# A change to a kernel

A Trainium2 kernel in raw Bass. Each change is traced through the code before it is run; then its result is given, and at the end why.

## The inputs

From the reference program:

~~~python
D_MODEL = 1024
BATCH = 1
SEQ = 512
DEPTH = 2
GRID_W = 64
Q_BLOCK = 128
N_BRANCHES = 4
BRANCH_WIDTH = 256
A_Q_HEADS = 4
A_KV_HEADS = 2
A_HEAD_DIM = 64
ROPE_THETA = 10000.0
SSM_HEADS = 4
SSM_HEAD_DIM = 64
SSM_GROUPS = 2
SSM_STATE = 128
SSM_CONV = 5
SSM_CHUNK = 128
DIFF_HEADS = 4
DIFF_QK_DIM = 32
DIFF_V_DIM = 64
REL_BUCKETS = 32
REL_MAX_DIST = 128
SGU_GROUPS = 4
SGU_GROUP_DIM = 64
SGU_CHUNK = 128
N_EXPERTS = 16
EC_CAPACITY = 2
D_FF_EXPERT = 1024
PLE_DIM = 256
EPS = 1e-6
IN_SIZES = (
    A_Q_HEADS * A_HEAD_DIM, A_KV_HEADS * A_HEAD_DIM, A_KV_HEADS * A_HEAD_DIM,
    SSM_HEADS * SSM_HEAD_DIM, SSM_HEADS * SSM_HEAD_DIM,
    SSM_GROUPS * SSM_STATE, SSM_GROUPS * SSM_STATE, SSM_HEADS, SSM_HEADS,
    DIFF_HEADS * 2 * DIFF_QK_DIM, DIFF_HEADS * 2 * DIFF_QK_DIM, DIFF_HEADS * DIFF_V_DIM,
    2 * SGU_GROUPS * SGU_GROUP_DIM,
)
IN_WIDTH = sum(IN_SIZES)
CONV_CH = SSM_HEADS * SSM_HEAD_DIM + 2 * SSM_GROUPS * SSM_STATE
N_MIXERS = 2
def setup_inputs(seed=0):
    out = dict(first_inputs(seed))
    for name, value in second_inputs(seed + 1).items():
        if name != "x":
            out[name + "_2"] = value
    return out
def setup_inputs(seed=0):
    import zlib
    import numpy as np
    out = dict(_drawn_inputs(seed))
    spreads = {}
    factors = {'g_qnorm': 6.839, 'g_knorm': 6.635, 'd_skip': 2.954, 'g_ple': 3.607, 'ffn_conv_b_2': 2.77}
    for name, (base, spread) in spreads.items():
        noise = np.random.default_rng([zlib.crc32(name.encode()), seed]).standard_normal(out[name].shape)
        drawn = base * np.exp(spread * noise) if base else spread * noise
        out[name] = __import__('jax').numpy.asarray(drawn.astype(out[name].dtype))
    for name, factor in factors.items():
        out[name] = (out[name] * factor).astype(out[name].dtype)
    return out
~~~

## The kernel

This version passes the check below. Parts that the changes do not touch are left out, as marked.

~~~python
import math
from contextlib import ExitStack, contextmanager
import concourse.bass as bass
import numpy as np
from concourse import mybir
F32 = mybir.dt.float32
F32R = mybir.dt.float32r
ALU = mybir.AluOpType
ACT = mybir.ActivationFunctionType
AXX = mybir.AxisListType.X
P = 128
S = 512
D = 1024
TB = S // P
KT = D // P
# ... lines 16 to 18 left out
REL_W = 1024
# ... lines 20 to 36 left out
class Signal:
    def __init__(self, nc, ctx, name):
        self.sem = ctx.enter_context(nc.semaphore(name))
        self.base = 0
        self.made = 0
    def inc(self):
        self.made += 1
        return self.sem, 1
# ... lines 45 to 47 left out
    def ge(self, n):
        return self.sem, self.base + n
    def own(self):
        return self.sem, self.made
class Order:
    def __init__(self, eng, done):
        self.eng, self.done = eng, done
# ... lines 55 to 57 left out
class Signals:
    def __init__(self, nc, ctx):
        self.nc, self.ctx, self.all, self.free = nc, ctx, {}, []
# ... lines 61 to 80 left out
class Tile:
    def __init__(self, srcs, groups, needs=None, pre_act=None, pre_dve=None):
        self.srcs, self.groups, self.needs, self.pre_act, self.pre_dve = srcs, groups, needs, pre_act, pre_dve
        self.elems = elements(srcs)
class Group:
    def __init__(self, steps, n, act=None, dve=None):
        self.steps, self.n, self.act, self.dve, self.needs = steps, n, act, dve, None
class Ring:
    def __init__(self, v, ctx, size, raw_slots, at=None):
        nc, sig = v.nc, v.sig
        def sb(name, i, dt):
            if at is None:
                return ctx.enter_context(nc.sbuf_tensor(v.name(f"{name}{i}"), [P, size], dt))
            n = {"w_raw": 0, "w_hi": raw_slots, "w_lo": raw_slots + 2}[name] + i
            return nc.alloc_sbuf_tensor_at(v.name(f"{name}{i}"), [P, size], dt, offset=at + n * size * 4)
        self.RAW = raw_slots
        self.raw = [sb("w_raw", i, F32) for i in range(raw_slots)]
        self.w_hi, self.w_lo = [sb("w_hi", i, F32R) for i in range(2)], [sb("w_lo", i, F32R) for i in range(2)]
        self.loaded = [sig(f"w_loaded{i}") for i in range(raw_slots)]
        self.hi_made, self.lo_made = sig("w_hi_made"), sig("w_lo_made")
        self.hi_start, self.lo_start = self.hi_made.made, self.lo_made.made
        self.tiles, self.due, self.elems, self.summed = 0, {}, {}, {}
        self.highs = self.rests = 0
    def hi_ready(self, n):
        return self.hi_made.sem, self.hi_start + n + 1
    def lo_ready(self, n):
        return self.lo_made.sem, self.lo_start + n + 1
    def load(self, sp, n, srcs):
# ... lines 109 to 113 left out
        for at, src in srcs:
            k, c = src.shape[1:]
            sp.dma_start(self.raw[n % self.RAW][:, at:at + k * c].rearrange("p (k c) -> p k c", k=k), src).then_inc(*s.dma())
        self.due[n], self.elems[n] = s.made, elements(srcs)
    def high(self, act, n):
# ... lines 119 to 121 left out
        act.wait_ge(self.loaded[n % self.RAW].sem, self.due[n])
        if n >= 2:
            act.wait_ge(*self.summed[n - 2])
        e = self.elems[n]
        act.activation(self.w_hi[n % 2][:, 0:e], self.raw[n % self.RAW][:, 0:e], ACT.Copy).then_inc(*self.hi_made.inc())
    def rest(self, dve, n):
        if n < self.rests:
            return
        self.rests = n + 1
        dve.wait_ge(*self.hi_ready(n))
        e = self.elems[n]
# ... lines 133 to 139 stand in the diff
        self.n0 = self.ring.tiles
        self.ring.tiles += len(tiles)
        self.first, self.flat = [], []
        for t in tiles:
            self.first.append(len(self.flat))
            self.flat += t.groups
        self.first.append(len(self.flat))
        summed = sig("group_summed")
        for n in range(len(tiles)):
            self.ring.summed[self.n0 + n] = summed.sem, summed.base + self.first[n + 1]
# ... lines 150 to 156 stand in the diff
        self.act_n, self.dve_n = [], []
        a = d = 0
        for g in self.flat:
            a += g.act is not None
            d += g.dve is not None
# ... lines 162 to 172 left out
    def first_high(self, act):
        self.ring.high(act, self.n0)
    def first_rest(self, dve):
        self.ring.rest(dve, self.n0)
    def run(self, pool=None, after_load=None, side=None, lead=None, tail=None, following=()):
        v, tiles, first, flat, ring, n0 = self.v, self.tiles, self.first, self.flat, self.ring, self.n0
# ... lines 179 to 184 stand in the diff
                of_w = isinstance(st[0], int)
                if of_w:
                    st = hi[:, st[0]:st[0] + st[1]], lo[:, st[0]:st[0] + st[1]]
                if isinstance(mv[0], int):
                    mv = hi[:, mv[0]:mv[0] + mv[1]], lo[:, mv[0]:mv[0] + mv[1]]
                yield st, mv, of_w
        with nc.Block() as block:
# ... lines 192 to 208 left out
            def _(act):
# ... lines 210 to 213 left out
                for n, t in enumerate(tiles):
# ... lines 215 to 220 left out
                    for i, g in enumerate(t.groups):
                        if g.act:
                            act.wait_ge(*summed.ge(first[n] + i + 1))
                            g.act(act, self.bank[first[n] + i]).then_inc(*act_took.inc())
# ... lines 225 to 231 left out
            def _(dve):
# ... lines 233 to 235 left out
                ring.rest(dve, n0)
                for n, t in enumerate(tiles):
                    if lead and n == lead.tile:
                        lead.dve_main(dve)
                    late = n == count - 1 and len(t.groups) > 4
                    if (n + 1 < count or following) and not late:
# ... lines 242 to 247 stand in the diff
                            dve.wait_ge(*summed.ge(k + 1))
                            if act_n[k]:
                                dve.wait_ge(*act_took.ge(act_n[k]))
# ... lines 251 to 256 stand in the diff
                            ring.rest(dve, n0 + n + 1)
            def bank_free(pe, k):
                b = self.before[k]
                if b is not None:
                    if act_n[b]:
# ... lines 262 to 269 stand in the diff
                last = []
                for kt in range(KT):
                    pe.wait_ge(*lead.hi_done.ge(kt + 1))
                    for out, steps in groups:
# ... lines 274 to 279 stand in the diff
                        st, mv, of_w = steps[kt]
                        ins = pe.matmul(out, st[not of_w], mv[of_w], start=False, stop=(kt == KT - 1))
                        if kt == KT - 1:
                            last.append(ins)
                for i, ins in enumerate(last):
                    ins.then_inc(*summed.inc())
            @block.tensor
            def _(pe):
                if lead:
                    lead.pe_start(pe)
                for n, t in enumerate(tiles):
                    if lead and n == lead.tile:
                        lead.pe_before_tile(pe)
# ... lines 293 to 300 stand in the diff
                            if tail:
                                tail.tail_pe(pe, k)
                        continue
                    for i, g in enumerate(t.groups):
                        k = first[n] + i
                        bank_free(pe, k)
# ... lines 307 to 315 left out
                        last.then_inc(*summed.inc())
                        if side:
                            side.pe(pe, k)
                        if lead and n < lead.tile:
                            lead.pe_during(pe, i)
                        if tail:
# ... lines 322 to 328 stand in the diff
        self.v, self.gains, self.sq, self.bank = v, gains, sq, v.ps[7]
        self.squares, self.gathered, self.summed, self.rms, self.rstd, self.rows, self.scaled, self.hi_done, self.lo_done = (
            sig(n) for n in Norm.SIGNALS)
        self.squares_before, self.gathered_before = self.squares.made, self.gathered.made
        self.kt_of = {}
        if dense:
            took = v.sig("dve_took")
            self.kt_of = {k: kt for kt, k in enumerate(groups)}
            self.adds = [(took.sem, took.base + dense.dve_n[k]) for k in groups]
    SIGNALS = ("x_squares", "squares_gathered", "squares_summed", "rms_ready", "rstd_ready", "rstd_rows", "h_scaled", "norm_hi", "norm_lo")
    def added(self, kt):
        return self.adds[kt]
    def squared(self, n):
        return self.squares.sem, self.squares_before + n
    def gathered_to(self, n):
        return self.gathered.sem, self.gathered_before + n
    def square(self, act, kt):
        act.wait_ge(*self.added(kt))
        act.activation(self.sq[:, kt, :], self.v.x[:, kt, :], ACT.Square).then_inc(*self.squares.inc())
    def gather_squares(self, eng):
        for kt in range(1, 6):
# ... lines 350 to 352 left out
            eng.tensor_tensor(self.sq[:, 0, :], self.sq[:, 0, :], self.sq[:, kt, :], ALU.add).then_inc(*self.gathered.inc())
    def sums(self, pe):
        pe.wait_ge(*self.gathered_to(5))
        for n, kt in enumerate((0, 6, 7)):
            if n:
                pe.wait_ge(*self.squared(kt + 1))
            for tb in range(TB):
                last = pe.matmul(self.bank[:, tb:tb + 1], self.sq[:, kt, tb * P:(tb + 1) * P], self.v.ones[:, 0:1], start=(n == 0 and tb == 0), stop=(n == 2 and tb == TB - 1))
        last.then_inc(*self.summed.inc())
    def root_table(self, act):
        act.activation(self.v.unused[:], self.v.ones[:, 0:TB], ACT.Sqrt)
    def root(self, act):
        act.wait_ge(*self.summed.ge(1))
        act.activation(self.v.rms[:], self.bank[:, 0:TB], ACT.Sqrt, scale=1.0 / D, bias=self.v.eps[:, 0:1]).then_inc(*self.rms.inc())
    def reciprocal(self, dve):
        dve.wait_ge(*self.rms.ge(1))
        dve.reciprocal(self.v.rstd[:], self.v.rms[:]).then_inc(*self.rstd.inc())
    def spread_to(self, pe, bank, per_token):
        for tb in range(TB):
            last = pe.matmul(bank[:, tb * P:(tb + 1) * P], per_token[:, tb:tb + 1].to_broadcast([P, P]), self.v.ident[:], start=True, stop=True)
        last.then_inc(*self.rows.inc())
    def spread(self, pe):
        pe.wait_ge(*self.rstd.ge(1))
        self.spread_to(pe, self.bank, self.v.rstd)
    def scale(self, dve):
        v = self.v
        dve.wait_ge(*self.rows.ge(1))
        for kt in range(KT):
            dve.scalar_tensor_tensor(out=v.h_plain[:, kt, :], in0=v.x[:, kt, :], scalar=self.gains[:, kt:kt + 1], in1=self.bank[:],
                                     op0=ALU.mult, op1=ALU.mult).then_inc(*self.scaled.inc())
    def low(self, dve):
        v = self.v
        for kt in range(KT):
            dve.wait_ge(*self.hi_done.ge(kt + 1))
            dve.tensor_tensor(v.h_lo[:, kt, :], v.h_plain[:, kt, :], v.h_hi[:, kt, :].bitcast(F32), ALU.subtract).then_inc(*self.lo_done.inc())
    def tail_act(self, act, k):
        kt = self.kt_of.get(k)
        if kt is not None and kt < KT - 1:
            self.square(act, kt)
        elif kt == KT - 1:
# ... lines 393 to 398 stand in the diff
        pass
    def pe_start(self, pe):
        pass
    def act_start(self, act):
        self.square(act, KT - 1)
        self.root(act)
    def dve_start(self, dve):
        self.reciprocal(dve)
    def pe_before_tile(self, pe):
        self.sums(pe)
        self.spread(pe)
    def act_main(self, act):
        v = self.v
        for kt in range(KT):
            act.wait_ge(*self.scaled.ge(kt + 1))
            act.activation(v.h_hi[:, kt, :], v.h_plain[:, kt, :], ACT.Copy).then_inc(*self.hi_done.inc())
# ... lines 415 to 420 stand in the diff
        self.gained = v.sig("router_gained")
    def gain_router(self, dve):
        v = self.v
        dve.tensor_tensor(v.w_router[:], v.w_router[:], self.gains.unsqueeze(2).to_broadcast([P, KT, 16]), ALU.mult).then_inc(*self.gained.inc())
# ... lines 425 to 430 left out
    def tail_pe(self, pe, k):
        kt = self.kt_of.get(k)
        if kt == 1:
            pe.wait_ge(*self.gained.ge(1))
        if kt:
            pe.wait_ge(*self.added(kt - 1))
            self.logits(pe, kt - 1)
    def gather_squares(self, eng):
        for kt in range(1, 7):
# ... lines 440 to 442 left out
            eng.tensor_tensor(self.sq[:, 0, :], self.sq[:, 0, :], self.sq[:, kt, :], ALU.add).then_inc(*self.gathered.inc())
    def sums(self, pe):
        for n, kt in enumerate((0, 7)):
            pe.wait_ge(*(self.squared(kt + 1) if n else self.gathered_to(6)))
            for tb in range(TB):
                last = pe.matmul(self.bank[:, tb:tb + 1], self.sq[:, kt, tb * P:(tb + 1) * P], self.v.ones[:, 0:1], start=(n == 0 and tb == 0), stop=(n == 1 and tb == TB - 1))
        last.then_inc(*self.summed.inc())
class StartNorm(Norm):
    def added(self, kt):
        return self.loaded[kt // 2]
    def gather_squares(self, dve):
        for kt in range(1, KT):
# ... lines 455 to 458 left out
    def sums(self, pe):
        pe.wait_ge(*self.gathered_to(KT - 1))
        for tb in range(TB):
            last = pe.matmul(self.bank[:, tb:tb + 1], self.sq[:, 0, tb * P:(tb + 1) * P], self.v.ones[:, 0:1], start=(tb == 0), stop=(tb == TB - 1))
        last.then_inc(*self.summed.inc())
    def act_start(self, act):
        pass
    def dve_start(self, dve):
        pass
    def pe_before_tile(self, pe):
        self.spread_to(pe, self.bank, self.v.rstd)
    def act_main(self, act):
        v = self.v
        super().act_main(act)
        for i in range(2):
            act.activation(v.rel_wide[:, i * S:(i + 1) * S], v.ps[3 + i][:], ACT.Copy).then_inc(*v.sig("rel_copied").inc())
class DoubleNorm(Norm):
    def __init__(self, v, turn, gains, sq, dense, groups):
        super().__init__(v, turn, gains, sq, dense, groups)
        self.second_sum, self.x_gained, self.pair_order = v.sig("second_sum"), v.sig("x_gained"), v.sig("double_norm_order")
# ... lines 479 to 485 left out
        kt = self.kt_of.get(k)
# ... lines 487 to 492 left out
    def act_start(self, act):
        v = self.v
        self.square(act, KT - 1)
        act.wait_ge(*self.summed.ge(1))
        act.activation(v.rms[:], self.sum_of(0), ACT.Sqrt, scale=1.0 / D, bias=v.eps[:, 0:1]).then_inc(*self.rms.inc())
        act.wait_ge(*self.second_sum.ge(1))
        act.activation(v.rms2[:], v.rstd2[:], ACT.Sqrt, scale=1.0 / D, bias=v.eps[:, 0:1]).then_inc(*self.rms.inc())
    def dve_start(self, dve):
        v = self.v
        order = Order(dve, self.pair_order)
        dve.wait_ge(*self.rms.ge(1))
        order(dve.reciprocal(v.rstd[:], v.rms[:]))
        order(dve.tensor_tensor(v.rstd2[:], v.rstd[:], v.rstd[:], ALU.mult))
        dve.tensor_tensor(v.rstd2[:], v.rstd2[:], self.sum_of(1), ALU.mult).then_inc(*self.second_sum.inc())
        dve.wait_ge(*self.rms.ge(2))
        order(dve.reciprocal(v.rstd2[:], v.rms2[:]))
        dve.tensor_tensor(v.rstd2[:], v.rstd2[:], v.rstd[:], ALU.mult).then_inc(*self.rstd.inc())
    def pe_before_tile(self, pe):
        self.part(pe, KT - 1).then_inc(*self.summed.inc())
        pe.wait_ge(*self.rstd.ge(1))
        self.spread_to(pe, self.bank, self.v.rstd2)
        self.spread_to(pe, self.v.ps[6], self.v.rstd)
# ... lines 515 to 517 left out
        for kt in kts:
# ... lines 519 to 521 left out
    nc, sig = v.nc, v.sig
# ... lines 523 to 544 left out
def h_slices(v, kt, c0=0, n=S):
# ... lines 546 to 558 left out
def out_tiles(v, w, a_hi, a_lo, kts=KT, needs=None):
    tiles = []
    for c in range(D // 256):
        groups = [Group([((kt * 256 + b * P, P), (a_hi[:, kt, :], a_lo[:, kt, :])) for kt in range(kts)], S, None, add_to_x(v, 2 * c + b)) for b in range(2)]
        tiles.append(Tile([(0, w_rows(w, c * 256, 256, kt=kts))], groups, needs=needs if c == 0 else None))
    return tiles
def k_part_tile(v, w, g, halves, needs):
    groups = [Group([((b * D + kt * P, P), halves[b]) for b in range(2)], S, None, add_to_x(v, kt)) for kt in range(KT)]
    return Tile([(0, w_rows(w, 0, D, k0=g * 256, kt=2))], groups, needs=needs)
class SmallValues:
    def __init__(self, v, layer):
        self.v, self.layer = v, slice(layer, layer + 1)
        self.cols_loaded, self.prods, self.exps = v.sig("cols_loaded"), v.sig("lambda_sums"), v.sig("lambda_exps")
# ... lines 572 to 579 left out
        tiles[2].pre_dve, tiles[3].pre_act, tiles[4].pre_dve = self.dve_sums, self.act, self.dve_lambda
# ... lines 581 to 597 left out
        at = COLS["conv_w"][0]
# ... lines 599 to 605 left out
def start_stage(v, norm, x_loaded):
    nc, sig = v.nc, v.sig
    W, K = REL_W, 1024
    v.rel_scratch = nc.dram_tensor("rel_scratch", [4, P * W], F32, kind="Internal").ap()
    def place(name, shape, at):
        return nc.alloc_sbuf_tensor_at(name, shape, F32, offset=v.layer_base + at)
    v.rel_wide, onehot, table = place("rel_wide", [P, W], 84 * K), place("bucket_onehot", [32, W], 64 * K), place("rel_table", [32, P], 68 * K)
    tables, loaded, early, made = sig("rel_tables_loaded"), sig("constants_loaded"), sig("norm_constants_loaded"), sig("rel_made")
    gain_squares = sig("gain_squares")
    with nc.Block() as block:
        @block.sync
        def _(sp):
            for i in range(4):
                sp.dma_start(v.x[:, 2 * i:2 * i + 2, :], v.io["x_t"].rearrange("(k p) t -> p k t", p=P)[:, 2 * i:2 * i + 2, :]).then_inc(*x_loaded[i].dma())
            first, second = mixer_first(v)
# ... lines 621 to 656 left out
class MixerWork:
# ... lines 658 to 663 left out
    def __init__(self, v):
        nc, sig = v.nc, v.sig
        K = 1024
        def place(name, shape, at, dt=F32):
            return nc.alloc_sbuf_tensor_at(v.name(name), shape, dt, offset=v.layer_base + at)
        self.v, self.sig = v, sig
# ... lines 670 to 699 left out
        self.sq = [place("squares0", [P, S], 6 * K), place("squares1", [P, S], z_at), place("squares2", [P, S], z_at + 2 * K)]
        self.pair_sq = [self.sq[0], self.kf]
        self.x_tok, self.b_tok = place("x_tok", [P, TB, 256], e_at), place("b_tok", [P, TB, 256], e_at + 4 * K)
        at = e_at + 8 * K
# ... lines 704 to 706 left out
        self.steps = [place(f"decay_steps{i}", [P, TB, P], at + 12 * K + 2 * K * i) for i in range(2)]
# ... lines 708 to 761 left out
        for j, at in enumerate(self.SSM):
# ... lines 763 to 765 left out
        for j, at in enumerate(self.SSM):
# ... lines 767 to 814 left out
        for k, at in enumerate(self.CONV):
# ... lines 816 to 822 left out
        for j, at in enumerate(self.SSM):
# ... lines 824 to 840 left out
        for u, (at, norm, _, _, _) in enumerate(self.DIFF):
            if at == slot:
                self.diff_maxima(dve, u)
        for u, (at, norm, _, _, _) in enumerate(self.DIFF):
            if norm == slot:
                self.diff_normalise(dve, u)
        for u, (at, norm, _, _, out) in enumerate(self.GQA):
# ... lines 848 to 872 left out
        for j, at in enumerate(self.SSM):
            if slot == at + 6:
                self.ssm_off(dve, j)
        for j, at in enumerate(self.SSM):
# ... lines 877 to 880 left out
        for j, at in enumerate(self.SSM):
# ... lines 882 to 888 left out
        sig = self.sig
# ... lines 890 to 909 left out
        summed, logs, rstd = (self.sig(name + s) for s in ("_summed", "_logs", "_rstd"))
# ... lines 911 to 1235 left out
        at = 4 * d + 2 * g
# ... lines 1237 to 1369 left out
def mixer(v, lead, turn):
    nc, sig, layer = v.nc, v.sig, v.layer
# ... lines 1372 to 1395 left out
    tiles = [features(CU, [gelu_to(m.uv[:, b, :]) for b in range(2)]), features(CV, [gelu_to(m.uv[:, 2 + b, :]) for b in range(2)]),
             features(CDQ, [scaled_query(b) for b in range(2)]), features(CDK, [copy_to(m.dk[:, b, :]) for b in range(2)]),
             Tile([(0, w_rows(w_in, CDV, 256))], [tokens_out(v, tb, 256, 256, copy_to(m.dval[:, tb, :])) for tb in range(TB)]),
             features(CQ, [copy_to(m.q[:, b, :]) for b in range(2)]),
             Tile([(0, w_rows(w_in, CKV, 256))], [features_out(v, 0, 256, copy_to(m.kf[:]))] + [
                 Group([(h_slices(v, kt, tb * P, P), (kt * 256 + P, P)) for kt in range(KT)], P, copy_to(m.val[:, tb, :])) for tb in range(TB)])]
# ... lines 1402 to 1404 left out
    tiles.append(features(CZ, [(z_tanh(b), z_gate(b)) for b in range(2)]))
# ... lines 1406 to 1432 left out
    def side_loads(sp, n):
# ... lines 1434 to 1450 left out
        first = n - (len(tiles) - 3)
# ... lines 1452 to 1459 left out
    dense = Dense(v, None, tiles, banks=v.ps[0:2], ring=v.ring)
    m.dense = dense
    tiles[-4].needs = sig("dve_took").ge(gate_adds)
    for t, n in ((12, 3), (20, 2), (28, 0), (36, 1)):
        tiles[t].groups[1].needs = {3: sig("sgu_lo"), 2: sig("diff_lo"), 0: sig("gqa_taken"), 1: sig("y_lo")}[n].ge(2)
    after = RouterNorm(v, turn, v.gain("g_moe"), v.h_plain, dense, range(len(dense.flat) - KT, len(dense.flat)))
    tiles[6].pre_dve = after.gain_router
    dense.run(after_load=side_loads, side=m, pool=m.pool, lead=lead, tail=after)
    return loads, after
def expert_ring(v):
    nc = v.nc
    size = 4 * D * 4
    K = 1024
# ... lines 1473 to 1475 left out
class ExpertLoads:
    NT, RING, EARLY = 12, 9, 4
    def __init__(self, v):
        self.v, self.ring = v, expert_ring(v)
        self.landed, self.first_landed = v.expert_landed, v.expert_first_landed
        self.first_tile = None
# ... lines 1482 to 1495 left out
def moe(v, loads, norm, small):
    nc, sig = v.nc, v.sig
# ... lines 1498 to 1501 left out
    ctx = ExitStack()
# ... lines 1503 to 1506 left out
    with ctx:
        def sb(name, shape, dt=F32):
            return ctx.enter_context(nc.sbuf_tensor(v.name(name), shape, dt))
# ... lines 1510 to 1546 left out
        with nc.Block() as block:
# ... lines 1548 to 1601 left out
            def vector_pair(dve, i):
# ... lines 1603 to 1606 left out
                for h in range(2):
                    dve.wait_ge(*at(g_act, i, h + 1))
                    dve.wait_ge(*(at(front, i, 2) if h == 0 else at(used, i, 8)))
                    rows = in_blocks(act_sb[:, h, :])
# ... lines 1611 to 1658 left out
            def tensor_router(pe):
                def turn(n):
# ... lines 1661 to 1793 left out
        small.added = lambda kt: at(sc_taken, NP - 1, kt + 1)
        small.scatter = lambda pe: tensor_scatter(pe, NP - 1, range(8))
        small.add = lambda dve: vector_add(dve, NP - 1)
    sig.stage_end()
class PleStart(Norm):
    tile = 1
    def __init__(self, v, turn):
        super().__init__(v, turn, v.gain("g_ple"), v.h_plain)
        nc, K = v.nc, 1024
        def place(name, shape, at, dt=F32):
            return nc.alloc_sbuf_tensor_at(v.name(name), shape, dt, offset=v.layer_base + at * K)
        self.p_t, self.p_hi, self.p_lo = place("p_t", [P, 2, S], 4), place("p_hi", [P, 2, S], 8, F32R), place("p_lo", [P, 2, S], 12, F32R)
        self.loaded, self.p_high = v.sig("p_loaded"), v.sig("p_hi_made")
        w_ple = v.io["w_ple"][v.layer, :, :].rearrange("a k n -> (a k) n")
        self.first = [[(0, w_rows(w_ple, 0, D, kt=2))]]
    def added(self, kt):
        raise NotImplementedError
# ... lines 1811 to 1831 left out
    def pe_before_tile(self, pe):
        pass
    def act_start(self, act):
        for kt in range(KT):
            self.square(act, kt)
        self.root_table(act)
# ... lines 1838 to 1840 left out
    def dve_start(self, dve):
        self.add(dve)
# ... lines 1843 to 1854 left out
def ple(v, lead, turn, following, next_norm):
    nc, sig, layer = v.nc, v.sig, v.layer
    def place(name, shape, at):
        return nc.alloc_sbuf_tensor_at(v.name(name), shape, F32, offset=v.layer_base + at * 1024)
    products, sq = place("p_products", [P, KT, S], 16), place("ple_squares", [P, KT, S], 50)
# ... lines 1860 to 1867 left out
    tiles = [Tile(lead.first[0], [Group([((kc * D + kt * P, P), (lead.p_hi[:, kc, :], lead.p_lo[:, kc, :])) for kc in range(2)], S, copy_to(products[:, kt, :]))
                                  for kt in range(KT)])]
# ... lines 1870 to 1872 left out
    dense = Dense(v, None, tiles, banks=v.ps[0:7], ring=v.ring)
    after = next_norm(sq, dense, range(KT, 2 * KT))
    loads = late_values(v)
    if v.next_small:
        v.next_small.wire(tiles)
        loads = v.next_small.load_at
    dense.run(lead=lead, tail=after, following=following, after_load=loads)
# ... lines 1880 to 1886 stand in the diff
    c = v.col2
    w_up, w_down = v.io["ffn_w_up_2"][layer], v.io["ffn_w_down_2"][layer]
    with ExitStack() as ctx:
        def sb(name, dt=F32):
            return ctx.enter_context(nc.sbuf_tensor(v.name(name), [P, S], dt))
# ... lines 1892 to 1896 left out
        steps = FB // 2
# ... lines 1898 to 1907 left out
        for s in range(steps):
# ... lines 1909 to 1925 left out
            def pre_act(act, s=s, i=i):
# ... lines 1927 to 1929 left out
                for b in range(2):
                    act.activation(y_hi[i][b][:], vacc[i][b][:], ACT.Copy).then_inc(*hi_done.inc())
            def pre_dve(dve, s=s, i=i):
                for b in range(2):
                    dve.wait_ge(*hi_done.ge(2 * s + b + 1))
                    dve.tensor_tensor(y_lo[i][b][:], vacc[i][b][:], y_hi[i][b][:].bitcast(F32), ALU.subtract).then_inc(*lo_done.inc())
            downs.append(k_part_tile(v, w_down, s, [(y_hi[i][b][:], y_lo[i][b][:]) for b in range(2)], (lo_done.sem, lo_done.base + 2 * s + 2)))
# ... lines 1937 to 1953 left out
            group += 8 if kind == "d" else 2
        tiles = [{"g": gates, "v": vals, "d": downs}[kind][s] for kind, s in order]
        for n, (kind, s) in enumerate(order):
# ... lines 1957 to 1963 stand in the diff
    def __init__(self, v, ctx, dense_done):
        nc, sig = v.nc, v.sig
        def sb(name, shape, dt=F32):
            return ctx.enter_context(nc.sbuf_tensor(v.name(name), shape, dt))
# ... lines 1968 to 1972 left out
        self.rows = [self.all_rows[:, 4 * i:4 * i + 4, :] for i in two]
# ... lines 1974 to 2053 left out
    def turn(self, pe, u):
# ... lines 2055 to 2061 left out
    def copies(self, act, u):
# ... lines 2063 to 2065 left out
        for j in range(2):
            act.wait_ge(*self.probs_turned.ge(2 * u + j + 1))
            act.activation(self.turned[u % 2][j][:, 0:nk, :], self.t_ps[j][:, 0:nk * P].rearrange("p (k q) -> p k q", q=P), ACT.Copy).then_inc(*self.copied.inc())
# ... lines 2069 to 2081 left out
    def take_high(self, act, u):
        act.wait_ge(*self.pv_done.ge(u + 1))
        act.activation(self.o_hi[:, u // 4, :], self.o_ps[:], ACT.Copy).then_inc(*self.hi_taken.inc())
    def take_low(self, dve, u):
        n = u // 4
        dve.wait_ge(*self.hi_taken.ge(n + 1))
# ... lines 2088 to 2094 stand in the diff
    c = v.col2
    scratch = nc.dram_tensor("forget_scratch", [H, S], F32, kind="Internal").ap()
    with ExitStack() as ctx:
        tiles = []
        a = ForgettingAttention(v, ctx, lambda n: dense.act_done(n))
        t = [ctx.enter_context(nc.sbuf_tensor(v.name(f"f_tmp{i}"), [H, S], F32)) for i in range(3)]
# ... lines 2101 to 2117 left out
        def forget_sums(dve):
            dve.wait_ge(*dense.act_done(1))
# ... lines 2120 to 2140 left out
        def gain(kts, more=None):
            def rows(dve):
# ... lines 2143 to 2146 left out
        tiles[1].pre_act, tiles[1].pre_dve = constants_r, gain(range(0, 4))
        tiles[2].pre_act, tiles[2].pre_dve = forget_logs, gain(range(4, 8), forget_sums)
        tiles[3].needs, tiles[4].needs = lead.x_gained.ge(8), constants.ge(2)
        for g in range(4):
            tiles.append(k_part_tile(v, w_out, g, [(a.o_hi[:, 2 * g + b, :], a.o_lo[:, 2 * g + b, :]) for b in range(2)], a.lo_taken.ge(2 * g + 2)))
        def forget_rows(sp, n):
# ... lines 2153 to 2157 left out
            if n >= 4 and (n - 4) % 3 == 0 and g < 4:
                if g >= 2:
                    sp.wait_ge(*a.maxed.ge(16 * (g - 1)))
                for i in range(4):
# ... lines 2162 to 2168 stand in the diff
    C, NCH = 64, 8
    def __init__(self, v, ctx, dense_done):
        nc, sig = v.nc, v.sig
        def sb(name, shape, dt=F32):
            return ctx.enter_context(nc.sbuf_tensor(v.name(name), shape, dt))
# ... lines 2174 to 2194 left out
    def steps(self, slot):
# ... lines 2196 to 2252 left out
    def sums(self, dve, g):
        for i in range(2):
            h = 2 * g + i
            b = self.b_sum[:, i, :]
            dve.wait_ge(*self.log_ok.ge(h + 1))
            self.order(dve, dve.tensor_tensor_scan(b, self.v.chunk_mask[:], b, 0.0, ALU.mult, ALU.add))
            bv = b.rearrange("p (n c) -> p n c", c=self.C)
            if g >= 1:
                dve.wait_ge(*self.kt_ok.ge(h - 1))
            dve.tensor_tensor(self.eend[i][:].rearrange("p (n c) -> p n c", c=self.C), bv[:, :, self.C - 1:self.C].to_broadcast([P, self.NCH, self.C]),
                              bv, ALU.subtract).then_inc(*self.b_ok.inc())
            self.order(dve, dve.tensor_scalar(self.f[:, i, :], self.f[:, i, :], -1.0, 1.0, ALU.mult, ALU.add))
# ... lines 2265 to 2273 left out
    def operands(self, dve, g):
        for i in range(2):
            h = 2 * g + i
            dve.wait_ge(*self.e_ok.ge(3 * h + 3))
            self.order(dve, dve.tensor_copy(self.decay[:, i, :], self.eb[i][:].rearrange("p (n c) -> p n c", c=self.C)[:, :, self.C - 1]))
            dve.tensor_tensor(self.enb[i][:], self.enb[i][:], self.f[:, i, :], ALU.mult)
            dve.tensor_tensor(self.eend[i][:], self.eend[i][:], self.f[:, i, :], ALU.mult)
            dve.scalar_tensor_tensor(out=self.eb[i][:], in0=self.eb[i][:], scalar=0.5, in1=self.q[:, i, :], op0=ALU.mult, op1=ALU.mult).then_inc(*self.ops_ok.inc())
# ... lines 2282 to 2349 left out
    def take_out(self, act, h):
# ... lines 2351 to 2355 left out
        act.activation(self.o[:, i, :], self.o_ps[:], ACT.Copy).then_inc(*self.oc_ok.inc())
# ... lines 2357 to 2359 left out
    def roots(self, act, g):
        for h in (2 * g, 2 * g + 1):
            act.wait_ge(*self.sum_ok.ge(h + 1))
            act.activation(self.rs[h % 2][:], (self.kt_ps, self.a_ps)[h % 2][:], ACT.Ln, scale=1.0 / P, bias=self.v.eps[:, 0:1]).then_inc(*self.ln_ok.inc())
        for h in (2 * g, 2 * g + 1):
            act.wait_ge(*self.ln_ok.ge(h + 1))
            act.activation(self.rs[h % 2][:], self.rs[h % 2][:], ACT.Exp, scale=-0.5).then_inc(*self.rstd_ok.inc())
    def scale(self, dve, h):
# ... lines 2368 to 2371 left out
        dve.tensor_tensor(o, o, self.gate[g % 2][:, i, :], ALU.mult).then_inc(*self.scaled.inc())
    def take_high(self, act, h):
        act.wait_ge(*self.scaled.ge(h + 1))
        act.activation(self.o_hi[:, h, :], self.o[:, h % 2, :], ACT.Copy).then_inc(*self.hi_taken.inc())
    def take_low(self, dve, h):
        dve.wait_ge(*self.hi_taken.ge(h + 1))
# ... lines 2378 to 2384 stand in the diff
    with ExitStack() as ctx:
        r = GatedRecurrence(v, ctx, lambda n: dense.dve_done(n) if n % 4 != 2 else dense.act_done(n))
        lb = r.lb
# ... lines 2388 to 2392 left out
        def bounds_dve(dve):
            v.order(dve.tensor_tensor(lb[:, 2, :], c("lb0"), c("lb1"), ALU.max))
            v.order(dve.tensor_tensor(lb[:, 0, :], c("lb0"), lb[:, 2, :], ALU.subtract))
            dve.tensor_tensor(lb[:, 1, :], c("lb1"), lb[:, 2, :], ALU.subtract).then_inc(*lbs.inc())
# ... lines 2397 to 2419 left out
        tiles = []
        for g in range(4):
            done = r.ops_ok.ge(2 * g) if g >= 1 else None
            gated = r.scaled.ge(2 * g - 2) if g >= 2 else None
            tiles.append(Tile([(0, w_rows(w, g * 256, 256))], [features_out(v, i * P, 256, tanh_to(r.q, g, i, done), times_one_more(r.q, i)) for i in range(2)]))
            tiles.append(Tile([(0, w_rows(w, D + g * 256, 256))], [features_out(v, i * P, 256, tanh_to(r.f, g, i, done), forget(2 * g + i)) for i in range(2)]))
            tiles.append(Tile([(0, w_rows(w, 2 * D + g * 256, 256))], [tokens_out(v, tb, 256, 256, inputs_to(g, tb)) for tb in range(TB)]))
            tiles.append(Tile([(0, w_rows(w, 3 * D + g * 256, 256))], [
                features_out(v, i * P, 256, tanh_to(r.gate[g % 2], g, i, gated), times_one_more(r.gate[g % 2], i)) for i in range(2)]))
# ... lines 2429 to 2436 stand in the diff
    v = Env()
    v.nc, v.io, v.out = nc, io, out
    names = {}
    def name(n):
        names[n] = names.get(n, 0) + 1
        return f"{n}_{names[n]}"
    v.name = name
    ctx = ExitStack()
    with ctx:
        v.sig = Signals(nc, ctx)
        def sb(n, shape, dt=F32):
            return ctx.enter_context(nc.sbuf_tensor(n, shape, dt))
        v.ps = [ctx.enter_context(nc.psum_tensor(f"bank{i}", [P, S], F32)) for i in range(8)]
# ... lines 2450 to 2455 left out
        v.h_plain = nc.alloc_sbuf_tensor_at("h_plain", [P, KT, S], F32, offset=v.h_base + 16 * D)
        v.ring_base = aligned(nc.sbuf_base)
        v.ring = Ring(v, ctx, 8 * 256, 2)
# ... lines 2459 to 2462 left out
        v.gains, v.ones_gain, v.gain_pair = sb("gains", [P, 88]), sb("ones_gain_squares", [P, KT, 2]), sb("gain_pair", [P, KT])
# ... lines 2464 to 2469 left out
        for turn in range(2):
# ... lines 2471 to 2476 left out
        first = ExitStack()
        with first:
            def sb1(n, shape):
                return first.enter_context(nc.sbuf_tensor(n, shape, F32))
# ... lines 2481 to 2492 left out
            for layer in range(DEPTH):
                v.layer = slice(layer, layer + 1)
                if layer == 0:
                    v.small_values = SmallValues(v, 0)
                    with v.sig.part():
                        x_loaded = [v.sig(f"x_loaded{i}") for i in range(4)]
                        lead = StartNorm(v, 0, v.gain("g_mix"), v.h_plain)
                        lead.loaded = [(s.sem, s.made + 16) for s in x_loaded]
# ... lines 2501 to 2504 left out
                with v.sig.part():
# ... lines 2506 to 2509 left out
                    if last:
                        lead = ple(v, lead, 0, fox_first(v), lambda sq, dense, groups: DoubleNorm(v, 0, v.gain_pair, sq, dense, groups))
                    else:
                        now, v.layer = v.layer, slice(layer + 1, layer + 2)
                        following, next_gain, v.layer = mixer_first(v), v.gain("g_mix"), now
                        lead = ple(v, lead, 1, following, lambda sq, dense, groups: Norm(v, 1, next_gain, sq, dense, groups))
        assert late_base == aligned(nc.sbuf_base)
# ... lines 2517 to 2526 stand in the diff
    t = np.arange(S)
    f32 = np.float32
# ... lines 2529 to 2569 left out
        at, wd = COLS[n]
# ... lines 2571 to 2591 left out
        at, wd = COLS2[n]
# ... lines 2593 to 2613 left out
~~~

## The check

Each version is built for the chip and then run in the instruction-level simulator with its race detector on. The run must end, and the outputs must be finite and agree with the reference within bounds. A version can fail by a data race, a semaphore race, a deadlock, NaN or inf, wrong values, a read of memory that it has not written, or a refusal by the build. The simulator fills memory that was never written with NaN and refuses most reads of bytes that still belong to an earlier tile.

## Change 1, to the kernel above

~~~diff
--- before.py
+++ after.py
@@ -133,7 +133,7 @@
         dve.tensor_tensor(self.w_lo[n % 2][:, 0:e], self.raw[n % self.RAW][:, 0:e], self.w_hi[n % 2][:, 0:e].bitcast(F32),
                           ALU.subtract).then_inc(*self.lo_made.inc())
 class Dense:
-    def __init__(self, v, ctx, tiles, raw_slots=3, banks=None, at=None, ring=None):
+    def __init__(self, v, ctx, tiles, raw_slots=3, banks=None, at=None, ring=None, first_banks=()):
         self.v, self.tiles = v, tiles
         sig = v.sig
         self.ring = ring or Ring(v, ctx, max(t.elems for t in tiles), raw_slots, at)
@@ -150,7 +150,7 @@
         banks = banks or v.ps
         self.bank, self.before, last_in = [], [], {}
         for k in range(len(self.flat)):
-            bank = banks[k % len(banks)]
+            bank = first_banks[k] if k < len(first_banks) else banks[(k - len(first_banks)) % len(banks)]
             self.bank.append(bank)
             self.before.append(last_in.get(id(bank)))
             last_in[id(bank)] = k
@@ -179,6 +179,9 @@
         act_n, dve_n, count = self.act_n, self.dve_n, len(self.tiles)
         nc, sig = v.nc, v.sig
         summed, act_took, dve_took = sig("group_summed"), sig("act_took"), sig("dve_took")
+        raw = lead is not None and lead.raw
+        if raw:
+            lead.follow(self)
         def operands(n, g):
             hi, lo = ring.w_hi[(n0 + n) % 2], ring.w_lo[(n0 + n) % 2]
             for st, mv in g.steps:
@@ -242,6 +245,8 @@
                         ring.rest(dve, n0 + n + 1)
                     if t.pre_dve:
                         t.pre_dve(dve)
+                    if raw and n == lead.tile:
+                        ring.rest(dve, n0 + n + 2)
                     for i, g in enumerate(t.groups):
                         if g.dve:
                             k = first[n] + i
@@ -251,6 +256,8 @@
                             g.dve(dve, self.bank[k]).then_inc(*dve_took.inc())
                         if side:
                             side.dve(dve, first[n] + i)
+                        if tail:
+                            tail.tail_dve(dve, first[n] + i)
                         if lead and n < lead.tile:
                             lead.dve_during(dve, i)
                         if late and following and i == 1:
@@ -262,8 +269,28 @@
                         pe.wait_ge(*act_took.ge(act_n[b]))
                     if dve_n[b]:
                         pe.wait_ge(*dve_took.ge(dve_n[b]))
-            def first_tile_by_rows(pe):
+            def raw_tile_by_rows(pe):
                 n = lead.tile
+                groups = [(self.bank[first[n] + i][:, 0:g.n], list(operands(n, g))) for i, g in enumerate(tiles[n].groups)]
+                for i in range(len(groups)):
+                    bank_free(pe, first[n] + i)
+                for kt in range(KT):
+                    pe.wait_ge(*lead.raw_high_to(kt + 1))
+                    for out, steps in groups:
+                        w_hi, w_lo = steps[kt][0]
+                        pe.matmul(out, w_hi, lead.raw_hi[:, kt, :], start=(kt == 0), stop=False)
+                        pe.matmul(out, w_lo, lead.raw_hi[:, kt, :], start=False, stop=False)
+                    if kt == 1:
+                        lead.sums(pe)
+                    if kt == 3:
+                        lead.spread(pe)
+                for kt in range(KT):
+                    pe.wait_ge(*lead.raw_rest_to(kt + 1))
+                    for out, steps in groups:
+                        last = pe.matmul(out, steps[kt][0][0], lead.raw_lo[:, kt, :], start=False, stop=(kt == KT - 1))
+                        if kt == KT - 1:
+                            last.then_inc(*lead.raw_summed.inc())
+            def first_tile_by_rows(pe, n):
                 groups = [(self.bank[first[n] + i][:, 0:g.n], list(operands(n, g))) for i, g in enumerate(tiles[n].groups)]
                 for i in range(len(groups)):
                     bank_free(pe, first[n] + i)
@@ -274,6 +301,8 @@
                         st, mv, of_w = steps[kt]
                         pe.matmul(out, st[0], mv[0], start=(kt == 0), stop=False)
                         pe.matmul(out, st[of_w], mv[not of_w], start=False, stop=False)
+                if raw:
+                    pe.wait_ge(*summed.ge(first[n]))
                 for kt in range(KT):
                     pe.wait_ge(*lead.lo_done.ge(kt + 1))
                     for out, steps in groups:
@@ -293,8 +322,11 @@
                     pe.wait_ge(*ring.lo_ready(n0 + n))
                     if t.needs:
                         pe.wait_ge(*t.needs)
-                    if lead and n == lead.tile:
-                        first_tile_by_rows(pe)
+                    if lead and n in ((lead.tile, lead.tile + 1) if raw else (lead.tile,)):
+                        if raw and n == lead.tile:
+                            raw_tile_by_rows(pe)
+                        else:
+                            first_tile_by_rows(pe, n)
                         for k in range(first[n], first[n + 1]):
                             if side:
                                 side.pe(pe, k)
@@ -322,7 +354,7 @@
                             tail.tail_pe(pe, k)
         sig.stage_end()
 class Norm:
-    tile = 0
+    tile, raw = 0, False
     def __init__(self, v, turn, gains, sq, dense=None, groups=None):
         def sig(name):
             return v.sig(f"{name}{turn}")
@@ -393,6 +425,8 @@
             self.root_table(act)
     def tail_pe(self, pe, k):
         pass
+    def tail_dve(self, dve, k):
+        pass
     def tail_pool(self, pool):
         self.gather_squares(pool)
     def pool_start(self, pool):
@@ -415,6 +449,70 @@
     def dve_main(self, dve):
         self.scale(dve)
         self.low(dve)
+class RawNorm(Norm):
+    raw = True
+    def __init__(self, v, turn, gains, sq, dense, groups, at, rows_at):
+        super().__init__(v, turn, gains, sq, dense, groups)
+        self.raw_hi, self.raw_lo = (v.nc.alloc_sbuf_tensor_at(v.name(n), [P, KT, S], F32R, offset=at + 16 * 1024 * i) for i, n in enumerate(("raw_hi", "raw_lo")))
+        self.rows_kept = v.nc.alloc_sbuf_tensor_at(v.name("rstd_rows_kept"), [P, S], F32, offset=rows_at)
+        self.raw_high_done, self.raw_rest_done, self.raw_summed, self.rows_copied = (v.sig(n) for n in RawNorm.RAW_SIGNALS)
+        self.raw_before = self.raw_high_done.made, self.raw_rest_done.made
+    RAW_SIGNALS = ("raw_high", "raw_rest", "raw_summed", "rstd_rows_copied")
+    def follow(self, dense):
+        self.ring, self.next, self.raw_groups = dense.ring, dense.n0 + 1, [dense.bank[k][:, 0:g.n] for k, g in enumerate(dense.tiles[0].groups)]
+    def raw_high_to(self, n):
+        return self.raw_high_done.sem, self.raw_before[0] + n
+    def raw_rest_to(self, n):
+        return self.raw_rest_done.sem, self.raw_before[1] + n
+    def raw_high(self, act, kt):
+        act.wait_ge(*self.added(kt))
+        act.activation(self.raw_hi[:, kt, :], self.v.x[:, kt, :], ACT.Copy, scale=self.gains[:, kt:kt + 1]).then_inc(*self.raw_high_done.inc())
+    def raw_rest(self, dve, kt):
+        dve.wait_ge(*self.raw_high_to(kt + 1))
+        dve.scalar_tensor_tensor(out=self.raw_lo[:, kt, :], in0=self.v.x[:, kt, :], scalar=self.gains[:, kt:kt + 1], in1=self.raw_hi[:, kt, :].bitcast(F32),
+                                 op0=ALU.mult, op1=ALU.subtract).then_inc(*self.raw_rest_done.inc())
+    def tail_act(self, act, k):
+        kt = self.kt_of.get(k)
+        if kt is not None and kt < KT - 1:
+            self.square(act, kt)
+            self.raw_high(act, kt)
+        elif kt == KT - 1:
+            self.root_table(act)
+    def tail_dve(self, dve, k):
+        kt = self.kt_of.get(k)
+        if kt is not None and 4 <= kt < KT - 1:
+            self.raw_rest(dve, kt - 4)
+    def act_start(self, act):
+        self.square(act, KT - 1)
+        self.raw_high(act, KT - 1)
+        self.root(act)
+    def dve_start(self, dve):
+        for kt in range(3, KT - 1):
+            self.raw_rest(dve, kt)
+        self.reciprocal(dve)
+        self.raw_rest(dve, KT - 1)
+    def pe_before_tile(self, pe):
+        pass
+    def act_main(self, act):
+        act.wait_ge(*self.rows.ge(1))
+        act.activation(self.rows_kept[:], self.bank[:], ACT.Copy).then_inc(*self.rows_copied.inc())
+        super().act_main(act)
+    def scale_row(self, dve, kt):
+        v = self.v
+        dve.scalar_tensor_tensor(out=v.h_plain[:, kt, :], in0=v.x[:, kt, :], scalar=self.gains[:, kt:kt + 1], in1=self.rows_kept[:],
+                                 op0=ALU.mult, op1=ALU.mult).then_inc(*self.scaled.inc())
+    def dve_main(self, dve):
+        dve.wait_ge(*self.rows_copied.ge(1))
+        for kt in range(KT):
+            if kt == 2:
+                self.ring.rest(dve, self.next)
+            self.scale_row(dve, kt)
+        self.scale_sums(dve)
+        self.low(dve)
+    def scale_sums(self, dve):
+        for i, out in enumerate(self.raw_groups):
+            dve.wait_ge(*self.raw_summed.ge(i + 1))
+            dve.tensor_tensor(out, out, self.rows_kept[:], ALU.mult).then_inc(*self.v.sig("group_summed").inc())
 class RouterNorm(Norm):
     def __init__(self, v, turn, gains, sq, dense, groups):
         super().__init__(v, turn, gains, sq, dense, groups)
@@ -1880,7 +1978,7 @@
     return after
 def ffn_first(v, layer):
     return [[(0, w_rows(v.io["ffn_w_up_2"][layer], at, 256))] for at in (0, 22 * P)]
-def ffn(v, layer, lead, following, next_gain, turn):
+def ffn(v, layer, lead, following, next_norm):
     nc, sig = v.nc, v.sig
     FB = 22
     F = FB * P
@@ -1957,7 +2055,7 @@
             if kind == "d":
                 tiles[n - 1].pre_act, tiles[n - 1].pre_dve = hooks[s]
         dense = Dense(v, None, tiles, banks=v.ps[0:7], ring=v.ring)
-        after = Norm(v, turn, next_gain, v.h_plain, dense, range(len(dense.flat) - KT, len(dense.flat)))
+        after = next_norm(v.h_plain, dense, range(len(dense.flat) - KT, len(dense.flat)))
         dense.run(lead=lead, tail=after, following=following)
         return after
 class ForgettingAttention:
@@ -2088,7 +2186,7 @@
         dve.tensor_tensor(self.o_lo[:, n, :], self.o_ps[:], self.o_hi[:, n, :].bitcast(F32), ALU.subtract).then_inc(*self.lo_taken.inc())
 def fox_first(v):
     return [[(0, w_rows(v.io["att_w_in_2"][0], D, 256))], [(0, w_rows(v.io["w_forget"], 0, P))]]
-def fox(v, lead, following, next_gain, turn):
+def fox(v, lead, following, next_norm):
     nc, sig = v.nc, v.sig
     w, w_out = v.io["att_w_in_2"][0], v.io["att_w_out_2"][0]
     H = 16
@@ -2162,7 +2260,7 @@
                     h = 4 * g + i
                     sp.dma_start(a.rows[g % 2][:, i, :], scratch[h:h + 1, :].to_broadcast([P, S])).then_inc(*a.rows_in.dma())
         dense = Dense(v, None, tiles, banks=v.ps[0:3], ring=v.ring)
-        after = Norm(v, turn, next_gain, v.h_plain, dense, range(len(dense.flat) - KT, len(dense.flat)))
+        after = next_norm(v.h_plain, dense, range(len(dense.flat) - KT, len(dense.flat)))
         dense.run(after_load=forget_rows, side=a, lead=lead, tail=after, following=following)
         return after
 class GatedRecurrence:
@@ -2378,7 +2476,7 @@
         dve.tensor_tensor(self.o_lo[:, h, :], self.o[:, h % 2, :], self.o_hi[:, h, :].bitcast(F32), ALU.subtract).then_inc(*self.lo_taken.inc())
 def hgrn_first(v):
     return [[(0, w_rows(v.io["hgrn_w_in_2"][0], at, 256))] for at in (0, D)]
-def hgrn(v, lead, following, next_gain, turn):
+def hgrn(v, lead, following, next_norm):
     nc, sig = v.nc, v.sig
     w, w_out = v.io["hgrn_w_in_2"][0], v.io["hgrn_w_out_2"][0]
     c = v.col2
@@ -2429,8 +2527,8 @@
         for g in range(4):
             tiles.append(k_part_tile(v, w_out, g, [(r.o_hi[:, 2 * g + b, :], r.o_lo[:, 2 * g + b, :]) for b in range(2)], r.lo_taken.ge(2 * g + 2)))
         tiles[0].pre_act, tiles[0].pre_dve = bounds_act, bounds_dve
-        dense = Dense(v, None, tiles, banks=v.ps[0:3], ring=v.ring)
-        after = Norm(v, turn, next_gain, v.h_plain, dense, range(len(dense.flat) - KT, len(dense.flat)))
+        dense = Dense(v, None, tiles, banks=v.ps[0:3], ring=v.ring, first_banks=v.ps[5:7])
+        after = next_norm(v.h_plain, dense, range(len(dense.flat) - KT, len(dense.flat)))
         dense.run(side=r, lead=lead, tail=after, following=following)
         return after
 def program(nc, io, out):
@@ -2517,10 +2615,14 @@
         sb("late_values", [P, aligned(sum(late)) + 64])
         v.col2 = lambda n: v.cols2[:, COLS2[n][0]:COLS2[n][0] + COLS2[n][1]]
         col2 = v.col2
-        lead = fox(v, lead, ffn_first(v, 0), col2("g_ffn")[:, 0:8], 1)
-        lead = ffn(v, 0, lead, hgrn_first(v), col2("g_hgrn"), 0)
-        lead = hgrn(v, lead, ffn_first(v, 1), col2("g_ffn")[:, 8:16], 1)
-        lead = ffn(v, 1, lead, (), v.gains[:, 56:64], 0)
+        late_top = nc.sbuf_base
+        K = 1024
+        def raw_norm(turn, gains, at, rows_at):
+            return lambda sq, dense, groups: RawNorm(v, turn, gains, sq, dense, groups, late_top + at, late_top + rows_at)
+        lead = fox(v, lead, ffn_first(v, 0), raw_norm(1, col2("g_ffn")[:, 0:8], 0, 32 * K))
+        lead = ffn(v, 0, lead, hgrn_first(v), raw_norm(0, col2("g_hgrn"), 32 * K, 12 * K))
+        lead = hgrn(v, lead, ffn_first(v, 1), raw_norm(1, col2("g_ffn")[:, 8:16], 0, 32 * K))
+        lead = ffn(v, 1, lead, (), lambda sq, dense, groups: Norm(v, 0, v.gains[:, 56:64], sq, dense, groups))
         last_norm(v, lead)
 def shape_constants():
     i = np.arange(P)
~~~

### Trace

1. The diff in order.
 - `Dense` gains `first_banks`; only `hgrn` uses it (`v.ps[5:7]`, then `ps[0:3]`).
 - `run` gains `raw = lead.raw` and `lead.follow(self)`.
 - DVE gains `ring.rest(dve, n0 + n + 2)` at the lead tile, plus `tail.tail_dve`.
 - PE gains `raw_tile_by_rows` for tile 0. Tile 1 takes `first_tile_by_rows(pe, n)` with a wait on `summed.ge(first[n])`.
 - `RawNorm` adds `raw_hi` and `raw_lo` (16 KiB per partition each), `rows_kept` (2 KiB), and semaphores `raw_high`, `raw_rest`, `raw_summed`, `rstd_rows_copied`.
 - `ffn`, `fox` and `hgrn` take `next_norm`. Three stages end in a `RawNorm` (fox, ffn 0, hgrn); ffn 1 ends in a plain `Norm`.

2. Banks. With `first_banks` of two entries, k=0 gets ps[5], k=1 gets ps[6], k=2 gets `banks[0]`, k=5 gets `banks[0]` again with `before[5] = 2`. The norm's own bank is ps[7]. The recurrence's PSUM placement is not printed. Its decay work starts from the forget gate of tile 1, whose DVE work follows tile 0's on the same queue. Nothing printed breaks here.

3. Could the `group_summed` increments from two engines race? Tile 0's two come from DVE in `scale_sums`. PE adds its first only after `pe.wait_ge(*summed.ge(first[n]))`, which is base+2 for tile 1. DVE reaches 1 and 2, then PE reaches 3 and 4. The stage total is still `len(flat)`. That wait closes the question.

4. Could PE and DVE block each other at stage start? DVE's `dve_start` runs `raw_rest` 3 to 6, then waits for `rms`. That needs `lead.sums(pe)`, issued in `raw_tile_by_rows` at kt=1, behind `ring.lo_ready(n0)`. Low part n0 was already made under `following` in the preceding stage, and `rest` returns early for it. `sums` needs squares 7 and 8, and ACT's `act_start` gives square 8 before `root`. Then comes `spread` at kt=3, then the low pass, which needs `raw_rest(7)`, issued after the reciprocal. No cycle appears.

5. Could the early `ring.rest` calls block? `rest(next)` at kt=2 needs ACT's `high(n0+1)`; its position relative to `act_main` lies in omitted lines, so nothing rests on it. `rest(n0+2)` follows `scale_sums`, and `high(n0+2)` waits on `summed[n0]` = base+2, which DVE has by then made. `w_lo[n0 % 2]` is free, since `raw_summed` 2 follows PE's last read.

6. Operands. The raw tile takes `steps[kt][0]` as the weight pair, right for `features_out` tiles with the weights stationary: [128,128] against [128,512] in F32R, 512 columns being one bank, which is the Trainium skill's PSUM limit. `scale_sums` has one PSUM input, the other being `rows_kept` in SBUF, as the skill's PSUM page requires of VectorE.

7. Regions. Turn 1 places raw at 0 to 32 KiB and rows at 32 to 34. Turn 0 places raw at 32 to 64 KiB and rows at 12 to 14. The stage buffers under them are mostly not printed, so overlap cannot be settled.

8. Semaphore counts across stages. The base class names its signals per turn: `return v.sig(f"{name}{turn}")`. `RawNorm` instead uses `v.sig(n) for n in RawNorm.RAW_SIGNALS`, with no turn, so all three instances share `raw_high` and `raw_rest`. It then fixes `self.raw_before = self.raw_high_done.made, self.raw_rest_done.made` at construction. When is the second instance constructed relative to the first one's remaining increments?

9. Counting, with both counters starting at some m; take m=0.
 - Fox's run has `RawNorm` #1 as tail. `tail_act` calls `raw_high` for kt 0 to 6: `raw_high.made` = 7. `tail_dve` at kt 4, 5, 6 calls `raw_rest` 0, 1, 2: `raw_rest.made` = 3.
 - Ffn 0 executes `after = next_norm(...)` before `dense.run(lead=lead, ...)`. Instance #2 therefore records `raw_before` = (7, 3).
 - Then `dense.run` emits #1's rest: `raw_high(7)` in `act_start` (8), and `raw_rest` 3 to 7 in `dve_start` (8).
 - The same run's tail emits #2's `raw_high` 0 to 6, making 9 to 15, and `raw_rest` 0 to 2, making 9 to 11.

10. The waits of #2. `raw_rest(0)` waits on `raw_high_to(1)` = 7+1 = 8, already met by #1's last `raw_high`. The writer of `raw_hi[:, 0, :]` for #2 makes 9. At kt=1 the wait is 9 while its row's writer makes 10; at kt=2 it is 10 against 11. In ffn 0's tail every DVE read of `raw_hi` row kt is ordered only after the writer of row kt-1.

11. Does something else order ACT's `raw_high(0)` before DVE's `raw_rest(0)`? DVE issues it after the add of the fifth last group. That add waits on `group_summed` from PE. `add_to_x` groups have `act` None, so no `act_took` wait. PE's `bank_free` for these adds waits on `dve_took`, or at most on ACT's reads of earlier groups. The following `ring.rest` at i==1 waits for an ACT high part whose position relative to `raw_high(0)` is unprinted; it could order row 0 only if ACT issued it late. Row 2, read at kt=6, still has no edge after ACT's `raw_high(2)`, since its wait of 10 is met by row 1's write.

12. The PE side in hgrn is worse. `raw_rest_to(kt+1)` = 3+kt+1, so the last wait is 11. The tail of ffn 0 already brought the counter to 11, while rows 3 to 7 of `raw_lo` make 12 to 16 in `dve_start`. PE's low pass has no effective wait for `raw_lo[:, 3..7, :]`. Its `spread` wait on `rstd` does cover rows 3 to 6, which DVE issues before `reciprocal` and which run earlier in its queue, but row 7 comes after the reciprocal: its write and PE's read are unordered. `raw_high_to(8)` = 15 likewise does not cover row 7, which makes 16.

13. Are `raw_summed` and `rstd_rows_copied` affected? They use `ge` with `base`, and both are incremented only in the consuming stage, so they hold.

14. Weighing. The binding fault is the stale `raw_before` over names shared between turns. It is present on every schedule, first in ffn 0's tail: ACT writes `raw_hi` rows while DVE reads them without a covering wait; then `raw_lo` row 7 in hgrn. Timing may often leave the values right, but the race detector should report unordered accesses to SBUF. A semaphore race or stale values is the lesser alternative. The forecast is a data race.

Verdict before the run: it fails with a data race (chance of passing: 4 in 100).

### Result

The version failed with a data race.

~~~text
RaceCondition: Single-core race (core 0)
READ(x) without proper synchronization with prior op WRITE(x) which is DVE instruction #1926, but this READ is only synchronized with DVE instructions through #1923.
Prior Instruction I-19052 : DVE TensorTensor wait:S[act_took]>=229 out=[dt.float32@x_set:[[4096, 128], [1, 512]]] in=[dt.float32@x_set:[[4096, 128], [1, 512]], dt.float32@bank5_set:[[512, 128], [1, 512]]] op=AluOpType.add  update:S[dve_took]++1
Current Instruction I-19068 : DVE TensorScalarPtr wait:S[rel_loaded]>=171 out=[dt.float32r@raw_lo_2_17958_set:[[4096, 128], [1, 512]]] in=[dt.float32@x_set:[[4096, 128], [1, 512]], dt.float32@cols_second_50_set+1:[[401, 128], [1, 1]], dt.float32@raw_hi_2_17957_set:[[4096, 128], [1, 512]]] op0=AluOpType.mult reverse0=False op1=AluOpType.subtract reverse1=False apply_transpose=False is_tensor_scalar_addr=False is_scalar_tensor_tensor=True is_tensor_tensor_scan=False negate_second_output=False  update:S[sgu_tables]++1
~~~

## Trying a fix

Steps 8 to 11 found this: the second instance's `raw_rest(2)`, writing `raw_lo_2` under the stale 171 count, reads an `x` row whose add is DVE #1926, while its synchronisation reaches only #1923. Names carrying `turn`, as in `Norm`, keep two neighbouring instances' counters apart.

~~~diff
--- before.py
+++ after.py
@@ -456,5 +456,5 @@
         self.raw_hi, self.raw_lo = (v.nc.alloc_sbuf_tensor_at(v.name(n), [P, KT, S], F32R, offset=at + 16 * 1024 * i) for i, n in enumerate(("raw_hi", "raw_lo")))
         self.rows_kept = v.nc.alloc_sbuf_tensor_at(v.name("rstd_rows_kept"), [P, S], F32, offset=rows_at)
-        self.raw_high_done, self.raw_rest_done, self.raw_summed, self.rows_copied = (v.sig(n) for n in RawNorm.RAW_SIGNALS)
+        self.raw_high_done, self.raw_rest_done, self.raw_summed, self.rows_copied = (v.sig(f"{n}{turn}") for n in RawNorm.RAW_SIGNALS)
         self.raw_before = self.raw_high_done.made, self.raw_rest_done.made
     RAW_SIGNALS = ("raw_high", "raw_rest", "raw_summed", "rstd_rows_copied")
~~~

Turns run 1, 0, 1, so `raw_before` is recorded while no other instance of its turn has increments left, and each row's wait then counts that row's own write; `raw_lo` row 7 in `hgrn` is covered too. Four more semaphores are asked for, likely affordable. Unprinted overlaps of `raw_hi` or `rows_kept` with stage buffers, and banks 5 and 6 in `hgrn`, could still hide a second fault. A pass is the likelier outcome. Chance of passing: 87 in 100.

The patched version passed the check.

The pass confirms the cure for the simulator; the patched version was not run on a chip. Each turn now counts its own increments, and the change stays whole. The try's "`raw_rest(2)`" is false: `raw_lo_2` and `x` carry no offset in the message, so the read is of row 0, by `raw_rest(0)`. The suffixes on `raw_summed` and `rstd_rows_copied` had no test of their own, so the run does not show that they are needed.

## Why change 1 failed

A wait orders a read only if the count it asks for cannot be met before the read's own producer has run. Queue order alone does not count for the race detector between two DVE instructions, and the Trainium skill's VectorE page says that the drain after a DVE op does not make a read-after-write by the next op safe. `Norm` keeps its counts apart by the turn in each name, and that protected its captured bases before the change.

On a chip (not run), the reported `x` pair is likely harmless: four other adds stand between, and the skill measured that one intervening DVE op removes the stale read. The unordered ACT write and DVE read of `raw_hi`, and the PE read of `raw_lo` row 7, are cross-engine hazards the skill calls real.

The trace in hindsight. Steps 8 to 10 decided it, and their counts hold when recounted, as does 11 against 16 in step 12. Step 12's 15 against 16 for `raw_hi` row 7 is counted rightly, but the `spread` wait on `rstd` covers that row too: ACT issues `raw_high(7)` before `root`, which the reciprocal waits for.

Step 11 is false in "the add of the fifth last group": kt=4 of 0 to 7 is the fourth last. Its "so no `act_took` wait" is false too: the message shows the add of row 0 with `wait:S[act_took]>=229`. That wait concerns ACT's reads of earlier groups and gives no edge to `raw_high(0)`, so the conclusion stands. It asked only about `raw_hi` and did not consider the `x` row that the message names. Its open doubt, whether the `following` high part orders row 0, is settled: an edge after `raw_high(0)` would also have covered add #1926, and none did.

The second hazard, `raw_lo` row 7 in step 12, has its own count in the patched version. Steps 2, 5, 7 and 13 rested partly on left-out lines. The pass settles 2, 5 and 7 for the simulator; it does not settle 13 for names without a turn, since the patch renames those two signals as well.

To carry over. When a change adds a signal whose base is captured at construction, check whether the previous user of that name still has increments to make afterwards. Then compare each wait value with the value its own producer makes.
